# A change to a kernel

A Trainium2 kernel in Tile for eight cores. Each change is traced through the code before it is run; then its result is given, and at the end why.

## The inputs

From the reference program:

~~~python
D_MODEL = 1024
BATCH = 1
SEQ = 256
DEPTH = 2
CTX_LEN = 256
GRID_W = 64
EPS = 1e-6
N_MOD = 9
GROUP_W = 256
MIX_W = 4 * GROUP_W
FNET_HEADS = 4
FNET_HD = GROUP_W // FNET_HEADS
MLA_HEADS = 4
QK_NOPE = 64
QK_ROPE = 32
AXIS_ROPE = QK_ROPE // 2
V_HD = 64
Q_RANK = 192
KV_RANK = 128
ROPE_BASE = 10000.0
Q_BLOCK = 128
SGU_HEADS = 4
SGU_HD = GROUP_W // SGU_HEADS
SGU_CHUNK = 128
POOL_WINDOWS = (2, 4, 8, 16)
POOL_GROUPS = len(POOL_WINDOWS)
POOL_HD = GROUP_W // POOL_GROUPS
D_FF = 2816
OFF_F = 0
OFF_Q = OFF_F + GROUP_W
OFF_KV = OFF_Q + Q_RANK
OFF_KR = OFF_KV + KV_RANK
OFF_G = OFF_KR + QK_ROPE
OFF_P = OFF_G + 2 * GROUP_W
IN_W = OFF_P + GROUP_W
kernel_name = "hybrid_parallel_group_diffusion_block"
_drawn_inputs = setup_float32
def setup_float32(seed: int = 0) -> dict:
    key = jax.random.key(0)
    ks = iter(jax.random.split(key, 32))
    f32 = jnp.float32
    def nrm(shape, scale):
        return jax.random.normal(next(ks), shape, f32) * scale
    def gain(shape):
        return 1.0 + 0.1 * jax.random.normal(next(ks), shape, f32)
    n = DEPTH
    return {
        "x": nrm((BATCH, SEQ, D_MODEL), 1.0),
        "c": nrm((BATCH, D_MODEL), 1.0),
        "ctx": nrm((BATCH, CTX_LEN, D_MODEL), 1.0),
        "c_ctx": nrm((D_MODEL,), 1.0),
        "w_ada": nrm((n, D_MODEL, N_MOD * D_MODEL), 0.5 * D_MODEL ** -0.5),
        "b_ada": nrm((n, N_MOD * D_MODEL), 0.02),
        "g_ffn1": gain((n, D_MODEL)),
        "w13_ffn1": nrm((n, D_MODEL, 2 * D_FF), D_MODEL ** -0.5),
        "w2_ffn1": nrm((n, D_FF, D_MODEL), D_FF ** -0.5),
        "g_mix": gain((n, D_MODEL)),
        "w_in": nrm((n, D_MODEL, IN_W), D_MODEL ** -0.5),
        "w_fnet": nrm((n, FNET_HEADS, FNET_HD, FNET_HD), FNET_HD ** -0.5),
        "g_q": gain((n, Q_RANK)),
        "w_uq": nrm((n, Q_RANK, MLA_HEADS * (QK_NOPE + QK_ROPE)), Q_RANK ** -0.5),
        "g_kv": gain((n, KV_RANK)),
        "w_ukv": nrm((n, KV_RANK, MLA_HEADS * (QK_NOPE + V_HD)), KV_RANK ** -0.5),
        "g_sgu": gain((n, SGU_HEADS, SGU_HD)),
        "w_sgu": nrm((n, SGU_HEADS, SGU_CHUNK, SGU_CHUNK), SGU_CHUNK ** -0.5),
        "b_sgu": gain((n, SGU_HEADS, SGU_CHUNK)),
        "w_pool": nrm((n, POOL_GROUPS, POOL_HD, POOL_HD), POOL_HD ** -0.5),
        "s_pool": gain((n, GROUP_W)),
        "w_out": nrm((n, MIX_W, D_MODEL), MIX_W ** -0.5),
        "g_ffn2": gain((n, D_MODEL)),
        "w13_ffn2": nrm((n, D_MODEL, 2 * D_FF), D_MODEL ** -0.5),
        "w2_ffn2": nrm((n, D_FF, D_MODEL), D_FF ** -0.5),
        "g_final": gain((D_MODEL,)),
    }
def setup_float32(seed=0):
    import zlib
    import numpy as np
    out = dict(_drawn_inputs(seed))
    spreads = {}
    factors = {'ctx': 5.379,
     'g_q': 8.0,
     'g_kv': 8.0,
     'g_sgu': 3.531,
     'b_sgu': 3.822,
     's_pool': 3.063,
     'g_ffn2': 2.776}
    for name, (base, spread) in spreads.items():
        noise = np.random.default_rng([zlib.crc32(name.encode()), seed]).standard_normal(out[name].shape)
        drawn = base * np.exp(spread * noise) if base else spread * noise
        out[name] = jnp.asarray(drawn.astype(out[name].dtype))
    for name, factor in factors.items():
        out[name] = (out[name] * factor).astype(out[name].dtype)
    return out
def setup_inputs():
    return {k: jnp.asarray(v).astype(jnp.bfloat16) for k, v in setup_float32(0).items()}
~~~

## The kernel

This version passes the check below. Parts that the changes do not touch are left out, as marked.

~~~python
import numpy as np
import ml_dtypes
from concourse import mybir
import concourse.bass as bass
BF = mybir.dt.bfloat16
F32 = mybir.dt.float32
FR = mybir.dt.float32r
AF = mybir.ActivationFunctionType
OP = mybir.AluOpType
AX = mybir.AxisListType
EPS = 1e-6
BIG = 1e18
L = 256
FF = 352
GROUP = [list(range(8))]
W8 = ("core_a", "core_b", "hbm")
def input_shard_spec():
    return {
        "x": (None, W8, None),
        "ctx": (None, W8, None),
        "c": (None, W8),
        "c_ctx": (W8,),
        "w_ada": (None, W8, None),
        "w2_ffn1": (None, W8, None),
        "w2_ffn2": (None, W8, None),
    }
def _tables():
# ... lines 28 to 32 left out
    for half in range(2):
# ... lines 34 to 41 left out
        for half in range(2):
# ... lines 43 to 51 left out
    kt = np.concatenate([cs[0], cs[1]], 0).astype(np.float32)
    qt = np.zeros((2, 128, 2, 128), np.float32)
    qt[:, :64] = 1.0
    for half in range(2):
# ... lines 56 to 61 left out
    ii = np.concatenate([np.zeros((64, 64)), np.tile(np.eye(32), (2, 2))], 1).astype(np.float32)
    return dict(dft=dft_half.astype(bf), pool=pool.astype(bf), kt=kt, qt=qt, cd=cd.astype(bf),
                ii=ii, eye=np.eye(128).astype(bf))
def kernel(tc, ins, outs):
    nc = tc.nc
    out = outs[0]
    V, S, P, G, D = nc.vector, nc.scalar, nc.tensor, nc.gpsimd, nc.sync
    pid = nc.partition_id()
    h = pid % 4
    half = pid // 4
    tabs = {k: nc.inline_tensor(v, name=f"tab_{k}") for k, v in _tables().items()}
    STR = ("x", "c")
    SI = {"x": 0, "c": 1}
    with tc.sbuf_pool(name="cst", bufs=1) as cst, \
# ... lines 76 to 83 left out
        def bank(s, shape, dt=F32):
            return pools[s].tile(shape, dt, name=f"ps{s}", tag=f"ps{s}")
        def ctile(shape, dt, name):
            return cst.tile(shape, dt, name=name)
        def after(dma, inst):
            tc.add_manual_dep(dma.ins, inst.ins.name,
                              mybir.DependencyInfo(mybir.DependencyClass.Sync, mybir.DependencyReason.DATA),
                              reason="load pacing")
        pace = [None]
        def load(dst, src):
            d = D.dma_start(out=dst, in_=src)
            if pace[0] is not None:
                after(d, pace[0])
                pace[0] = None
        cc2 = ctile([128, 2], BF, "cc2")
        load(cc2[:, 0:1], ins["c"].rearrange("o p -> p o"))
        S.dma_start(out=cc2[:, 1:2], in_=ins["c_ctx"].rearrange("(p o) -> p o", o=1))
        ada_t = {}
        def load_ada(l, j):
            t = wts.tile([128, 3072], BF, name=f"ada{l}{j}", tag=f"ada{(l * 3 + j) % 2}")
            load(t[:], ins["w_ada"][l, :, j * 3072:(j + 1) * 3072])
            ada_t[l, j] = t
        load_ada(0, 0)
        xin = ctile([64, 1024], BF, "xin")
        S.dma_start(out=xin[0:32, :], in_=ins["x"][0])
        S.dma_start(out=xin[32:64, :], in_=ins["ctx"][0])
        eye = ctile([128, 128], BF, "eye")
        S.dma_start(out=eye[:], in_=tabs["eye"][:])
# ... lines 112 to 116 left out
        def load_gains():
            V.memset(stg[:], 0.0)
            for i, nme in enumerate(("g_mix", "g_ffn2")):
                load(stg[i * 16:(i + 1) * 16, :], ins[nme].rearrange("l (c p) -> (l c) p", p=128))
            load(stg[32:40, :], ins["g_final"].rearrange("(c p) -> c p", p=128))
            load(stg[40:42, :], ins["g_kv"][:, :])
            load(stg[42:44, :], ins["g_q"][:, 0:128])
            load(stg[44:46, 64:128], ins["g_q"][:, 128:192])
        def gains():
            ps = bank("c", [128, 48], BF)
            P.transpose(ps[:], stg[:], eye[0:48, 0:48])
            V.tensor_copy(vt[:, 16:64], ps[:])
        w13, w2, wst, wi, wo = {}, {}, {}, {}, {}
        def load_w13(l, f, k):
            if k == 0:
                w13[l, f] = wts.tile([128, 8, 2 * FF], BF, name=f"w13_{l}{f}", tag=f"w13_{(2 * l + f - 1) % 2}")
            src = ins[f"w13_ffn{f}"][l].rearrange("(c p) n -> p c n", p=128)
            load(w13[l, f][:, :, k * FF:(k + 1) * FF], src[:, :, bass.ds(pid * FF + k * 2816, FF)])
        def load_w2(l, f):
            t = wts.tile([128, 3, 1024], BF, name=f"w2_{l}{f}", tag=f"w2_{(2 * l + f - 1) % 2}")
            src = ins[f"w2_ffn{f}"][l]
            load(t[:, 0:2, :], src[0:256, :].rearrange("(c p) d -> p c d", p=128))
            load(t[0:96, 2, :], src[256:352, :])
            w2[l, f] = t
        tb = {}
        def load_tables():
            for nme, shape, dt, src in (
                ("kt", [64, 256], F32, tabs["kt"][:]),
                ("ii0", [64, 128], F32, tabs["ii"][:]),
                ("qt", [128, 2, 128], F32, tabs["qt"][bass.ds(half, 1)].rearrange("o p a b -> (o p) a b")),
                ("cd", [64, 128], BF, tabs["cd"][:]),
                ("dft", [128, 2, 2, 128], BF, tabs["dft"][bass.ds(half, 1)].rearrange("o p a b c -> (o p) a b c")),
                ("pool", [128, 2, 128], BF, tabs["pool"][bass.ds(pid, 1)].rearrange("o p a b -> (o p) a b")),
            ):
                t = ctile(shape, dt, f"t_{nme}")
                load(t[:], src)
                tb[nme] = t
        mp = {}
        def load_mix(l):
            t = wts.tile([128, 8, 608], BF, name=f"wst{l}", tag="wst")
            src = ins["w_in"][l].rearrange("(c p) n -> p c n", p=128)
            load(t[:, :, 0:352], src[:, :, 256:608])
            for o, b in ((352, 0), (416, 1120), (480, 608), (544, 864)):
                load(t[:, :, o:o + 64], src[:, :, bass.ds(h * 64 + b, 64)])
            wst[l] = t
            uq = wts.tile([128, 2, 96], BF, name=f"uqs{l}", tag="uqs")
            load(uq[:, 0, :], ins["w_uq"][l, 0:128, bass.ds(h * 96, 96)])
            load(uq[64:128, 1, :], ins["w_uq"][l, 128:192, bass.ds(h * 96, 96)])
            ukv = wts.tile([128, 128], BF, name=f"ukvs{l}", tag="ukvs")
            load(ukv[:], ins["w_ukv"][l, :, bass.ds(h * 128, 128)])
            sg = wts.tile([128, 128], BF, name=f"sg{l}")
            load(sg[:], ins["w_sgu"][l, bass.ds(h, 1)].rearrange("o p q -> (o p) q"))
            bs = wts.tile([128, 1], BF, name=f"bs{l}")
            load(bs[:], ins["b_sgu"][l, bass.ds(h, 1), :].rearrange("o p -> p o"))
            wf = wts.tile([64, 64], BF, name=f"wf{l}")
            load(wf[:], ins["w_fnet"][l, bass.ds(h, 1)].rearrange("o p q -> (o p) q"))
            wp = wts.tile([128, 64], BF, name=f"wp{l}")
            load(wp[64:128], ins["w_pool"][l, bass.ds(h, 1)].rearrange("o p q -> (o p) q"))
            sp = wts.tile([64, 1], BF, name=f"sp{l}")
            load(sp[:], ins["s_pool"][l:l + 1, bass.ds(h * 64, 64)].rearrange("o p -> p o"))
            gs = wts.tile([128, 64], BF, name=f"gs{l}")
            load(gs[:], ins["g_sgu"][l, bass.ds(h, 1), :].broadcast_to([128, 64]))
            mp[l] = dict(uqs=uq, ukvs=ukv, sg=sg, bs=bs, wf=wf, wp=wp, sp=sp, gs=gs)
        def load_wo(l):
            o = wts.tile([128, 2, 1024], BF, name=f"wo{l}", tag="wo")
            for g, (p0, k) in enumerate(((0, 0), (64, 0), (64, 1), (0, 1))):
                load(o[p0:p0 + 64, k, :], ins["w_out"][l, bass.ds(h * 64 + g * 256, 64), :])
            wo[l] = o
        load_w13(0, 1, 0)
        zero = ctile([128, 128], F32, "zero")
        V.memset(zero[:], 0.0)
        ones = {}
# ... lines 189 to 196 left out
        agb = {s: rcv.tile([128, 8, 8, 32], BF, name=f"ag_{s}") for s in STR}
        agm = {s: rcv.tile([128, 8, 8, 32], FR, name=f"agm_{s}") for s in STR}
        aab = {s: rcv.tile([128, 8, 8, 32], BF, name=f"aa_{s}") for s in STR}
        adb = {i: rcv.tile([128, 8, 48], F32, name=f"ad_{i}") for i in range(3)}
        allrcv = [t[:] for t in [*agb.values(), *agm.values(), *aab.values(), *adb.values()]]
        NSEM = 6 + 11 + 10 + 1
        with tc.collective(replica_groups=GROUP, shared_outs=allrcv, sems=NSEM) as cc:
            free = list(cc.sems)
            def bcast(dst, src, **pat):
                s = free.pop(0)
                inc = cc.remote_dma_broadcast_einops(dst, src, remote_sem=s, **pat)
                cc.wait_inc(s, inc, acquire=[dst])
            csil = ctile([128, 4], BF, "csil")
            cf = wrk.tile([128, 2], F32, name="cf")
            ce = wrk.tile([128, 2], F32, name="ce")
# ... lines 212 to 217 left out
            vt = ctile([128, 64], F32, "vt")
            bada = ctile([128, 2, 72], F32, "bada")
            mods = {}
            def ada_send(l, j):
                ps = bank("c", [128, 24, 4])
                for q in range(24):
                    P.matmul(ps[:, q, :], ada_t[l, j][:, q * 128:(q + 1) * 128], csil[:], start=True, stop=True)
                hi = wrk.tile([128, 24, 2], F32, name="adh")
                V.tensor_copy(hi[:], ps[:, :, 0:2])
                part = wrk.tile([128, 24, 2], F32, name="adp")
                inst = V.tensor_tensor(part[:], hi[:], ps[:, :, 2:4], OP.add)
                bcast(adb[j][:], part[:].rearrange("p a b -> p (a b)"), repeat="R p f -> S p R f")
                return inst
            def ada_recv(l, j):
                red = wrk.tile([128, 48], F32, name="adr")
                V.tensor_reduce(red[:], adb[j][:].rearrange("p r f -> p f r"), AX.X, OP.add)
                m = ctile([128, 24, 2], F32, f"mod{l}{j}")
                V.tensor_tensor(m[:], red[:].rearrange("p (a b) -> p a b", b=2),
                                bada[:, l, j * 24:(j + 1) * 24].unsqueeze(2).to_broadcast([128, 24, 2]), OP.add)
                gi = (j * 16 + l * 8)
                V.scalar_tensor_tensor(m[:, 8:16, :], m[:, 8:16, :], 1.0,
                                       vt[:, gi:gi + 8].unsqueeze(2).to_broadcast([128, 8, 2]), OP.add, OP.mult)
                if j != 1:
                    V.tensor_scalar(m[:, 16:24, :], m[:, 16:24, :], 0.5, None, OP.mult)
                for s in STR:
                    si = SI[s]
                    mods[l, j, s] = (m[:, 8:16, si], m[:, 0:8, si], m[:, 16:24, si])
            hs = {}
            def bc(ap):
                return ap.unsqueeze(2).to_broadcast([128, 8, 32])
            def rstd_of(s):
                sq = wrk.tile([128, 8, 32], BF, name=f"sq{s}")
                S.activation(sq[:], hs[s][:], AF.Square)
                yield
                ps = bank(s, [128, 32])
                for d in range(8):
                    P.matmul(ps[:], ones["d"][:], sq[:, d, :], start=(d == 0), stop=(d == 7))
                rs = wrk.tile([128, 32], F32, name=f"rs{s}")
                S.activation(rs[:], ps[:], AF.Ln, bias=cols[EPS][:, 0:1])
                S.activation(rs[:], rs[:], AF.Exp, scale=-0.5)
                return rs
            nrm = {}
            def norm_send(s, l, j):
                A, Bt, _ = mods[l, j, s]
                hA = wrk.tile([128, 8, 32], F32, name=f"hA{s}")
                V.tensor_tensor(hA[:], hs[s][:], bc(A), OP.mult)
                rs = yield from rstd_of(s)
                V.tensor_tensor(hA[:], hA[:], rs[:].unsqueeze(1).to_broadcast([128, 8, 32]), OP.mult)
                xn = wrk.tile([128, 8, 32], FR if j == 1 else BF, name=f"xn{j == 1}{s}")
                inst = V.tensor_tensor(xn[:], hA[:], bc(Bt), OP.add)
                dst = (agm if j == 1 else agb)[s]
                bcast(dst[:], xn[:], repeat="R p a b -> S p R a b")
                nrm[s] = dst
                return inst
            def reduce_add(s, own_half):
                ps = bank(s, [128, 8, 32])
                aa = aab[s][:]
                if own_half:
                    aa = aa[:, bass.ds(half * 4, 4)]
                nsl = 4 if own_half else 8
                for r in range(nsl):
                    P.matmul(ps[:], eye[:], aa[:, r], start=(r == 0), stop=(r == nsl - 1))
                V.tensor_tensor(hs[s][:], hs[s][:], ps[:], OP.add)
            def turn(s, l, j):
                reduce_add(s, j == 2)
                yield
                return (yield from norm_send(s, l, j))
            def ffn(s, l, f):
                gate = mods[l, 0 if f == 1 else 2, s][2]
                wa, wb, n = w13[l, f], w2[l, f], nrm[s]
                g = wrk.tile([128, 3, L], BF, name=f"g{s}")
                r = wrk.tile([128, 3, L], F32, name=f"r{s}")
                def up(ps, sz, k, m):
                    o = k * FF + m * 128
                    for d in range(8):
                        P.matmul(ps, wa[:, d, o:o + sz], n[:, :, d, :], start=(d == 0), stop=(d == 7))
                def sig(ps, rr):
                    S.activation(rr, ps, AF.Exp, scale=-1.0)
                    V.tensor_scalar(rr, rr, BIG, 1.0, OP.min, OP.add)
                    S.activation(rr, rr, AF.Ln)
                    S.activation(rr, rr, AF.Exp, scale=-1.0)
                    V.tensor_tensor(rr, ps, rr, OP.mult)
                pA = bank(s, [128, 2, L])
                up(pA[:, 0, :], 128, 0, 0)
                up(pA[:, 1, :], 128, 0, 1)
                sig(pA[:], r[:, 0:2])
                yield
                pC = bank(s, [128, 2, L])
                up(pC[:96, 0, :], 96, 0, 2)
                up(pC[:96, 1, :], 96, 1, 2)
                sig(pC[:96, 0, :], r[:96, 2])
                V.tensor_tensor(g[:96, 2, :], r[:96, 2], pC[:96, 1, :], OP.mult)
                yield
                pB = bank(s, [128, 2, L])
                up(pB[:, 0, :], 128, 1, 0)
                V.tensor_tensor(g[:, 0, :], r[:, 0], pB[:, 0, :], OP.mult)
                yield
                up(pB[:, 1, :], 128, 1, 1)
                V.tensor_tensor(g[:, 1, :], r[:, 1], pB[:, 1, :], OP.mult)
                yield
                part = wrk.tile([128, 8, 8, 32], BF, name=f"part{s}")
                for d in range(8):
                    if d % 2 == 0:
                        ps = bank(s, [128, 2, L])
                    for i, k in enumerate((2, 0, 1)):
                        kz = 128 if k < 2 else 96
                        P.matmul(ps[:, d % 2, :], wb[:kz, k, d * 128:(d + 1) * 128], g[:kz, k, :], start=(i == 0), stop=(i == 2))
                    src = ps[:, d % 2, :].rearrange("p (s t) -> p s t", t=32)
                    if d % 2 == 0:
                        S.activation(part[:, :, d, :], src, AF.Copy, scale=gate[:, d:d + 1])
                    else:
                        inst = V.tensor_scalar(part[:, :, d, :], src, gate[:, d:d + 1], None, OP.mult)
                bcast(aab[s][:], part[:], rearrange="R p S a b -> S p R a b")
                return inst
            ii = ctile([64, 128], FR, "iir")
            def conv_in(l, eng):
                w, t = wts.tile([128, 8, 640], FR, name=f"wi{l}", tag="wi"), wst[l]
# ... lines 335 to 339 left out
                for a in range(2):
                    sv, dv = 320 + a * 16, 160 + a * 16
                    eng(w[:, :, dv:dv + 8], t[:, :, sv + 8:sv + 16])
                    eng(w[:, :, dv + 8:dv + 16], t[:, :, sv:sv + 8])
                yield
                eng(w[:, :, 0:128], t[:, :, 0:128])
                yield
                for d0 in (0, 4):
                    q = slice(d0, d0 + 4)
                    eng(w[:, q, 384:640], t[:, q, 352:608])
                    yield
            def mix_setup(l):
                p = mp[l]
                if l == 0:
                    V.tensor_copy(ii[:], tb["ii0"][:])
                us = p["uqs"]
                uq = wts.tile([128, 2, 128], FR, name=f"uq{l}", tag="uq")
                for k, q0 in ((0, 0), (1, 64)):
                    V.tensor_copy(uq[q0:, k, 0:96], us[q0:, k, :])
                    for a in range(2):
                        sv, dv = 64 + a * 16, 96 + a * 16
                        V.tensor_copy(uq[q0:, k, dv:dv + 8], us[q0:, k, sv + 8:sv + 16])
                        V.tensor_copy(uq[q0:, k, dv + 8:dv + 16], us[q0:, k, sv:sv + 8])
                p["uq"] = uq
                ukv = wts.tile([128, 192], FR, name=f"ukv{l}", tag="ukv")
                V.tensor_copy(ukv[:, 0:64], p["ukvs"][:, 0:64])
                V.tensor_copy(ukv[:, 64:128], zero[:, 0:64])
                V.tensor_copy(ukv[:, 128:192], p["ukvs"][:, 64:128])
                p["ukv"] = ukv
                rt2 = float(np.sqrt(2.0))
                gq = wts.tile([128, 2], F32, name=f"gq{l}")
                V.tensor_scalar(gq[:, 0:1], vt[:, 58 + l:59 + l], rt2, None, OP.mult)
                V.tensor_scalar(gq[64:128, 1:2], vt[64:128, 60 + l:61 + l], rt2, None, OP.mult)
                p["gq"] = gq
                ps = bank("c", [128, 256])
                P.matmul(ps[:, 0:128], p["sg"][:], eye[:], start=True, stop=True)
                P.matmul(ps[0:64, 128:192], tb["cd"][:, 0:64], p["wf"][:], start=True, stop=True)
                P.matmul(ps[0:64, 192:256], tb["cd"][:, 64:128], p["wf"][:], start=True, stop=True)
                sgT = wts.tile([128, 128], BF, name=f"sgT{l}")
                V.tensor_copy(sgT[:], ps[:, 0:128])
                p["sgT"] = sgT
                cw = wts.tile([128, 192], BF, name=f"cw{l}")
# ... lines 382 to 385 left out
                bsf = wts.tile([128, 1], F32, name=f"bsf{l}")
                V.tensor_copy(bsf[:], p["bs"][:])
                p["bsf"] = bsf
                spf = wts.tile([64, 1], F32, name=f"spf{l}")
                V.tensor_copy(spf[:], p["sp"][:])
                p["spf"] = spf
            def lnexp(ps, n, add, tag):
                rs = wrk.tile([128, n], F32, name=f"mrs{tag}")
                S.activation(rs[:], ps, AF.Ln, bias=cols[add][:, 0:1])
                S.activation(rs[:], rs[:], AF.Exp, scale=-0.5)
                return rs
            kvs = {}
            def mix(s, l, kv_only=False):
                w, p, n = wi[l], mp[l], nrm[s]
                gate = mods[l, 1, s][2]
                own = n[:, bass.ds(half * 4, 4)]
                p1 = bank(s, [128, 2, L])
                for k, o in ((0, 256), (1, 128)):
                    for d in range(8):
                        P.matmul(p1[:, k, :], w[:, d, o:o + 128], n[:, :, d, :], start=(d == 0), stop=(d == 7))
                    if k == 0:
                        sq = wrk.tile([128, L], FR, name=f"kvsq{s}")
                        S.activation(sq[:], p1[:, 0, :], AF.Square)
                p2 = bank(s, [128, 512])
                pq, pf, pg = p2[:, 0:128], p2[:, 128:384], p2[:, 384:512]
                p3 = bank(s, [128, 512])
                kr = wrk.tile([64, L], FR, name=f"kr{s}")
                P.matmul(p3[:, 0:256], ones["kv"][:], sq[:], start=True, stop=True)
                rs = lnexp(p3[:, 0:256], L, EPS, f"kv{s}")
                if not kv_only:
                    for d in range(8):
                        P.matmul(pq, w[:, d, 0:128], own[:, :, d, :], start=(d == 0), stop=(d == 7))
                kz = 64 if s == "x" else 32
                if s == "x":
                    V.tensor_tensor(kr[:], p1[0:64, 1, :], tb["kt"][:], OP.mult)
                else:
                    V.tensor_copy(kr[0:32], p1[0:32, 1, :])
                cn = wrk.tile([128, L], FR, name=f"ckv{s}")
                V.scalar_tensor_tensor(cn[:], p1[:, 0, :], vt[:, 56 + l:57 + l], rs[:], OP.mult, OP.mult)
                if not kv_only:
                    q2 = wrk.tile([128, 128], F32, name=f"q2{s}")
                    S.copy(q2[64:128, :], p1[64:128, 1, bass.ds(half * 128, 128)])
                    qsq = wrk.tile([128, 2, 128], FR, name=f"qsq{s}")
                    cq = wrk.tile([128, 2, 128], FR, name=f"cq{s}")
                    S.activation(qsq[:, 0, :], pq, AF.Square)
                    S.activation(qsq[64:128, 1, :], q2[64:128], AF.Square)
                    V.tensor_scalar(cq[:, 0, :], pq, p["gq"][:, 0:1], None, OP.mult)
                    V.tensor_scalar(cq[64:128, 1, :], q2[64:128], p["gq"][64:128, 1:2], None, OP.mult)
                    for d in range(8):
                        P.matmul(pg, w[:, d, 512:640], own[:, :, d, :], start=(d == 0), stop=(d == 7))
                    x2 = wrk.tile([128, 128], F32, name=f"x2{s}")
                    S.activation(x2[:], pg, AF.Square)
                    P.matmul(p3[:, 256:384], ones["1"][:], qsq[:, 0, :], start=True, stop=False)
                    P.matmul(p3[:, 256:384], ones["1"][64:128, :], qsq[64:128, 1, :], start=False, stop=True)
                    tq = lnexp(p3[:, 256:384], 128, 192 * EPS, f"q{s}")
                    V.tensor_scalar(x2[:], x2[:], 0.044715, 1.0, OP.mult, OP.add)
                    V.tensor_tensor(x2[:], x2[:], pg, OP.mult)
                    S.activation(x2[:], x2[:], AF.Exp, scale=-2.0 * float(np.sqrt(2.0 / np.pi)))
                    V.tensor_tensor(tq[:], tq[:], tb["qt"][:, SI[s], :], OP.mult)
                    for d in range(8):
                        P.matmul(pf, w[:, d, 384:512], n[:, :, d, :], start=(d == 0), stop=(d == 7))
                yield
                p4 = bank(s, [128, 512])
                pk, pv, pu = p4[:, 0:256], p4[:, 256:384], p4[:, 384:512]
                P.matmul(pk, ii[0:kz, :], kr[0:kz, :], start=True, stop=False)
                P.matmul(pk, p["ukv"][:, 0:128], cn[:], start=False, stop=True)
                kT = wrk.tile([128, L], FR, name=f"kT{s}")
                S.copy(kT[:], pk)
                for t in range(2):
                    P.matmul(pv[:, t * 64:(t + 1) * 64], cn[:, t * 128:(t + 1) * 128], p["ukv"][:, 128:192], start=True, stop=True)
                vv = wrk.tile([128, 2, 64], BF, name=f"vv{s}")
                V.tensor_copy(vv[:], pv.rearrange("p (a b) -> p a b", a=2))
                kvs[s] = (kT, vv)
                if kv_only:
                    return
                P.matmul(pu, p["uq"][:, 0, :], cq[:, 0, :], start=True, stop=False)
                P.matmul(pu, p["uq"][64:128, 1, :], cq[64:128, 1, :], start=False, stop=True)
                qT = wrk.tile([128, 128], FR, name=f"qT{s}")
                V.tensor_tensor(qT[:], pu, tq[:], OP.mult)
                V.tensor_scalar(x2[:], x2[:], BIG, 1.0, OP.min, OP.add)
                zf = wrk.tile([128, L], BF, name=f"zf{s}")
                S.copy(zf[:], pf)
                S.activation(x2[:], x2[:], AF.Ln)
                S.activation(x2[:], x2[:], AF.Exp, scale=-1.0)
                gl = wrk.tile([128, 128], BF, name=f"gl{s}")
                V.tensor_tensor(gl[:], pg, x2[:], OP.mult)
                yield
                p5 = bank(s, [128, 512])
                pA = p5[:, 0:384].rearrange("p (a b) -> p a b", a=2)
                for t in range(2):
                    P.matmul(pA[:, t, :], zf[:, t * 128:(t + 1) * 128], p["cw"][:], start=True, stop=True)
                zA = wrk.tile([128, 2, 192], BF, name=f"zA{s}")
                V.tensor_copy(zA[:], pA)
                P.matmul(p5[:, 384:512], gl[:], eye[:], start=True, stop=True)
                gt = wrk.tile([128, 128], BF, name=f"gt{s}")
                S.copy(gt[:], p5[:, 384:512])
                vsq = wrk.tile([128, 64], F32, name=f"vsq{s}")
                vs = wrk.tile([128, 1], F32, name=f"vs{s}")
                S.activation(vsq[:], gt[:, 64:128], AF.Square, scale=0.125, accum_out=vs[:])
                rv = lnexp(vs[:], 1, EPS, f"v{s}")
                vn = wrk.tile([128, 64], BF, name=f"vn{s}")
                V.scalar_tensor_tensor(vn[:], gt[:, 64:128], rv[:, 0:1], p["gs"][:], OP.mult, OP.mult)
                yield
                keys = [kvs[s]] + ([kvs["c"]] if s == "x" else [])
                nk = len(keys) * 256
                nch = nk // 128
                p6 = bank(s, [128, 512])
                for i, (kT_, _) in enumerate(keys):
                    P.matmul(p6[:, i * 256:(i + 1) * 256], qT[:], kT_[:], start=True, stop=True)
                mx = wrk.tile([128, 1], F32, name=f"mx{s}")
                V.tensor_reduce(mx[:], p6[:, 0:nk], AX.X, OP.max, negate=True)
                pe = wrk.tile([128, 512], BF, name=f"pe{s}")
                sm = wrk.tile([128, 1], F32, name=f"sm{s}")
                S.activation(pe[:, 0:nk], p6[:, 0:nk], AF.Exp, bias=mx[:, 0:1], accum_out=sm[:])
                rc = wrk.tile([128, 1], F32, name=f"rc{s}")
                V.reciprocal(rc[:], sm[:])
                dg = wrk.tile([128, 128], BF, name=f"dg{s}")
                V.tensor_scalar(dg[:], eye[:], rc[:, 0:1], None, OP.mult)
                p8 = bank(s, [128, 512])
                py = p8[:, 0:256].rearrange("p (a b) -> p a b", a=2)
                pz = p8[:, 256:320]
                for t in range(2):
                    P.matmul(py[0:64, 1, :], zA[:, t, 128:192], tb["pool"][:, t, :], start=(t == 0), stop=(t == 1))
                P.matmul(pz, p["sgT"][:], vn[:], start=True, stop=True)
                for i in range(4):
                    t, k = i % 2, i // 2
                    P.matmul(py[0:64, 0, :], zA[:, t, k * 64:(k + 1) * 64], tb["dft"][:, t, k, :], start=(i == 0), stop=(i == 3))
                su = wrk.tile([128, 64], BF, name=f"su{s}")
                V.scalar_tensor_tensor(su[:], pz, p["bsf"][:, 0:1], gt[:, 0:64], OP.add, OP.mult)
                yield
                p7 = bank(s, [128, 4, 128])
                for i in range(nch):
                    P.matmul(p7[:, i, :], pe[:, i * 128:(i + 1) * 128], dg[:], start=True, stop=True)
                pT = wrk.tile([128, 4, 128], BF, name=f"pT{s}")
                S.copy(pT[:, 0:nch, :], p7[:, 0:nch, :])
                P.matmul(py[64:128, 1, :], su[:], eye[:], start=True, stop=True)
                yT = wrk.tile([128, 2, 128], BF, name=f"yT{s}")
                V.tensor_scalar(yT[0:64, 1, :], py[0:64, 1, :], p["spf"][:, 0:1], None, OP.mult)
                V.tensor_copy(yT[64:128, 1, :], py[64:128, 1, :])
                V.tensor_copy(yT[0:64, 0, :], py[0:64, 0, :])
                yield
                for i in range(nch):
                    P.matmul(py[64:128, 0, :], keys[i // 2][1][:, i % 2, :], pT[:, i, :], start=(i == 0), stop=(i == nch - 1))
                S.copy(yT[64:128, 0, :], py[64:128, 0, :])
                yield
                part = wrk.tile([128, 8, 8, 32], BF, name=f"part{s}")
                pv2 = part[:].rearrange("p (u s) d t -> p u s d t", u=2)
                for d in range(8):
                    if d % 4 == 0:
                        ps = bank(s, [128, 4, 128])
                    for i, k in enumerate((1, 0)):
                        P.matmul(ps[:, d % 4, :], wo[l][:, k, d * 128:(d + 1) * 128], yT[:, k, :], start=(i == 0), stop=(i == 1))
                    src = ps[:, d % 4, :].rearrange("p (s t) -> p s t", t=32).unsqueeze(1).to_broadcast([128, 2, 4, 32])
                    if d % 2 == 0:
                        S.activation(pv2[:, :, :, d, :], src, AF.Copy, scale=gate[:, d:d + 1])
                    else:
                        inst = V.tensor_scalar(pv2[:, :, :, d, :], src, gate[:, d:d + 1], None, OP.mult)
                bcast(aab[s][:], part[:], rearrange="R p S a b -> S p R a b")
                return inst
            def step(g):
                try:
                    next(g)
                except StopIteration as e:
                    return e.value
            def run(g):
                while True:
                    try:
                        next(g)
                    except StopIteration as e:
                        return e.value
            def acopy(o, i):
                S.copy(o, i)
            def vcopy(o, i):
                V.tensor_copy(o, i)
            pace[0] = ada_send(0, 0)
            load_w13(0, 1, 1)
            ps = bank("x", [128, 8, 64], BF)
            for d in range(8):
                P.transpose(ps[:, d, :], xin[:, d * 128:(d + 1) * 128], eye[0:64, 0:64])
            for s in STR:
                o = SI[s] * 32
                hs[s] = ctile([128, 8, 32], F32, f"h_{s}")
                V.tensor_copy(hs[s][:], ps[:, :, o:o + 32])
            ps = bank("c", [128, 16], BF)
            P.transpose(ps[:], stg1[:], eye[0:16, 0:16])
            V.tensor_copy(vt[:, 0:16], ps[:])
            for l in range(2):
                ps = bank("c", [128, 72], BF)
                P.transpose(ps[:], bstg[:, l, :], eye[0:72, 0:72])
                V.tensor_copy(bada[:, l, :], ps[:])
            ada_recv(0, 0)
            gs = {s: norm_send(s, 0, 0) for s in STR}
            for s in STR:
                step(gs[s])
            for s in STR:
                pace[0] = step(gs[s])
            load_w2(0, 1)
            load_gains()
            load_ada(0, 1)
            load_tables()
            load_mix(0)
            pace[0] = run(ffn("x", 0, 1))
            load_wo(0)
            load_ada(0, 2)
# ... lines 590 to 604 left out
            step(cv)
            pace[0] = run(f)
            load_w13(0, 2, 1)
            load_w2(0, 2)
            run(cv)
            mix_setup(0)
            t = turn("c", 0, 1)
# ... lines 612 to 614 left out
            step(t)
            mx = mix("x", 0)
            step(mx)
            ada_recv(0, 2)
            step(mx)
            step(mx)
            mc = mix("c", 0)
            step(mc)
            step(mc)
            step(mx)
            step(mc)
            step(mx)
            step(mc)
            step(mx)
            pace[0] = step(mx)
            load_ada(1, 0)
            load_mix(1)
            load_w13(1, 1, 0)
            step(mc)
            step(mc)
            pace[0] = step(mc)
            load_wo(1)
            load_w13(1, 1, 1)
            load_w2(1, 1)
            load_ada(1, 1)
            t = {s: turn(s, 0, 2) for s in STR}
            for _ in range(3):
                for s in STR:
                    step(t[s])
            ada_send(1, 0)
# ... lines 645 to 650 left out
            step(f)
            pace[0] = run(f)
            load_ada(1, 2)
            ada_send(1, 1)
# ... lines 655 to 663 left out
            step(cv)
            pace[0] = run(f)
            load_w13(1, 2, 0)
            load_w13(1, 2, 1)
            load_w2(1, 2)
            run(cv)
            ada_recv(1, 1)
            mix_setup(1)
# ... lines 672 to 677 left out
            step(t)
            run(f)
            f = ffn("c", 1, 1)
            step(f)
# ... lines 682 to 687 left out
            step(t)
            run(f)
            t = turn("c", 1, 1)
            step(t)
            ada_send(1, 2)
            step(t)
            step(t)
            mx = mix("x", 1)
            step(mx)
            step(mx)
            step(mx)
            ada_recv(1, 2)
            run(mix("c", 1, kv_only=True))
            run(mx)
            run(turn("x", 1, 2))
            run(ffn("x", 1, 2))
            reduce_add("x", False)
            g = rstd_of("x")
            step(g)
            hA = wrk.tile([128, 8, 32], F32, name="hAx")
            V.tensor_tensor(hA[:], hs["x"][:], bc(vt[:, 48:56]), OP.mult)
            rs = step(g)
            xo = wrk.tile([128, 8, 32], BF, name="xo")
            V.tensor_tensor(xo[:], hA[:], rs[:].unsqueeze(1).to_broadcast([128, 8, 32]), OP.mult)
# ... lines 712 to 715 left out
            ot = wrk.tile([128, 2, 128], BF, name="ot")
# ... lines 717 to 723 left out
~~~

## The check

Each version is built for the chip and then run in the instruction-level simulator with its race detector on. The run must end, and the outputs must be finite and agree with the reference within bounds. A version can fail by a data race, a semaphore race, a deadlock, NaN or inf, wrong values, a read of memory that it has not written, or a refusal by the build. The simulator fills memory that was never written with NaN and refuses most reads of bytes that still belong to an earlier tile. Tile gives a tile its slot at its first write; tiles of one tag take their slots in the order in which the code first writes them, while other ready work may be reordered; a deadlock over slots is found when the kernel is built.

## Change 1, to the kernel above

~~~diff
--- before.py
+++ after.py
@@ -308,13 +308,11 @@
                 sig(pC[:96, 0, :], r[:96, 2])
                 V.tensor_tensor(g[:96, 2, :], r[:96, 2], pC[:96, 1, :], OP.mult)
                 yield
-                pB = bank(s, [128, 2, L])
-                up(pB[:, 0, :], 128, 1, 0)
-                V.tensor_tensor(g[:, 0, :], r[:, 0], pB[:, 0, :], OP.mult)
-                yield
-                up(pB[:, 1, :], 128, 1, 1)
-                V.tensor_tensor(g[:, 1, :], r[:, 1], pB[:, 1, :], OP.mult)
-                yield
+                for m in range(2):
+                    pB = bank(s, [128, L])
+                    up(pB[:], 128, 1, m)
+                    V.tensor_tensor(g[:, m, :], r[:, m], pB[:], OP.mult)
+                    yield
                 part = wrk.tile([128, 8, 8, 32], BF, name=f"part{s}")
                 for d in range(8):
                     if d % 2 == 0:
@@ -322,11 +320,13 @@
                     for i, k in enumerate((2, 0, 1)):
                         kz = 128 if k < 2 else 96
                         P.matmul(ps[:, d % 2, :], wb[:kz, k, d * 128:(d + 1) * 128], g[:kz, k, :], start=(i == 0), stop=(i == 2))
-                    src = ps[:, d % 2, :].rearrange("p (s t) -> p s t", t=32)
-                    if d % 2 == 0:
-                        S.activation(part[:, :, d, :], src, AF.Copy, scale=gate[:, d:d + 1])
-                    else:
-                        inst = V.tensor_scalar(part[:, :, d, :], src, gate[:, d:d + 1], None, OP.mult)
+                    if d % 2 == 1:
+                        for e in (d - 1, d):
+                            src = ps[:, e % 2, :].rearrange("p (s t) -> p s t", t=32)
+                            if e % 2 == 0:
+                                S.activation(part[:, :, e, :], src, AF.Copy, scale=gate[:, e:e + 1])
+                            else:
+                                inst = V.tensor_scalar(part[:, :, e, :], src, gate[:, e:e + 1], None, OP.mult)
                 bcast(aab[s][:], part[:], rearrange="R p S a b -> S p R a b")
                 return inst
             ii = ctile([64, 128], FR, "iir")
@@ -386,8 +386,9 @@
                 bsf = wts.tile([128, 1], F32, name=f"bsf{l}")
                 V.tensor_copy(bsf[:], p["bs"][:])
                 p["bsf"] = bsf
-                spf = wts.tile([64, 1], F32, name=f"spf{l}")
-                V.tensor_copy(spf[:], p["sp"][:])
+                spf = wts.tile([128, 1], F32, name=f"spf{l}")
+                V.memset(spf[:], 1.0)
+                V.tensor_copy(spf[0:64], p["sp"][:])
                 p["spf"] = spf
             def lnexp(ps, n, add, tag):
                 rs = wrk.tile([128, n], F32, name=f"mrs{tag}")
@@ -399,72 +400,77 @@
                 w, p, n = wi[l], mp[l], nrm[s]
                 gate = mods[l, 1, s][2]
                 own = n[:, bass.ds(half * 4, 4)]
-                p1 = bank(s, [128, 2, L])
-                for k, o in ((0, 256), (1, 128)):
+                p1 = bank(s, [128, L])
+                for d in range(8):
+                    P.matmul(p1[:], w[:, d, 256:384], n[:, :, d, :], start=(d == 0), stop=(d == 7))
+                sq = wrk.tile([128, L], FR, name=f"kvsq{s}")
+                S.activation(sq[:], p1[:], AF.Square)
+                p1b = bank(s, [128, L])
+                for d in range(8):
+                    P.matmul(p1b[:], w[:, d, 128:256], n[:, :, d, :], start=(d == 0), stop=(d == 7))
+                kr = wrk.tile([64, L], FR, name=f"kr{s}")
+                kz = 64 if s == "x" else 32
+                if s == "x":
+                    V.tensor_tensor(kr[:], p1b[0:64, :], tb["kt"][:], OP.mult)
+                else:
+                    V.tensor_copy(kr[0:32], p1b[0:32, :])
+                if not kv_only:
+                    q2 = wrk.tile([128, 128], F32, name=f"q2{s}")
+                    S.copy(q2[64:128, :], p1b[64:128, bass.ds(half * 128, 128)])
+                    p2 = bank(s, [128, 512])
+                    pq, pf, pg = p2[:, 0:128], p2[:, 128:384], p2[:, 384:512]
                     for d in range(8):
-                        P.matmul(p1[:, k, :], w[:, d, o:o + 128], n[:, :, d, :], start=(d == 0), stop=(d == 7))
-                    if k == 0:
-                        sq = wrk.tile([128, L], FR, name=f"kvsq{s}")
-                        S.activation(sq[:], p1[:, 0, :], AF.Square)
-                p2 = bank(s, [128, 512])
-                pq, pf, pg = p2[:, 0:128], p2[:, 128:384], p2[:, 384:512]
-                p3 = bank(s, [128, 512])
-                kr = wrk.tile([64, L], FR, name=f"kr{s}")
-                P.matmul(p3[:, 0:256], ones["kv"][:], sq[:], start=True, stop=True)
-                rs = lnexp(p3[:, 0:256], L, EPS, f"kv{s}")
+                        P.matmul(pq, w[:, d, 0:128], own[:, :, d, :], start=(d == 0), stop=(d == 7))
+                p3 = bank(s, [128, L])
+                P.matmul(p3[:], ones["kv"][:], sq[:], start=True, stop=True)
+                rs = lnexp(p3[:], L, EPS, f"kv{s}")
+                cn = wrk.tile([128, L], FR, name=f"ckv{s}")
+                V.scalar_tensor_tensor(cn[:], p1[:], vt[:, 56 + l:57 + l], rs[:], OP.mult, OP.mult)
                 if not kv_only:
                     for d in range(8):
-                        P.matmul(pq, w[:, d, 0:128], own[:, :, d, :], start=(d == 0), stop=(d == 7))
-                kz = 64 if s == "x" else 32
-                if s == "x":
-                    V.tensor_tensor(kr[:], p1[0:64, 1, :], tb["kt"][:], OP.mult)
-                else:
-                    V.tensor_copy(kr[0:32], p1[0:32, 1, :])
-                cn = wrk.tile([128, L], FR, name=f"ckv{s}")
-                V.scalar_tensor_tensor(cn[:], p1[:, 0, :], vt[:, 56 + l:57 + l], rs[:], OP.mult, OP.mult)
-                if not kv_only:
-                    q2 = wrk.tile([128, 128], F32, name=f"q2{s}")
-                    S.copy(q2[64:128, :], p1[64:128, 1, bass.ds(half * 128, 128)])
+                        P.matmul(pg, w[:, d, 512:640], own[:, :, d, :], start=(d == 0), stop=(d == 7))
+                    for d in range(8):
+                        P.matmul(pf, w[:, d, 384:512], n[:, :, d, :], start=(d == 0), stop=(d == 7))
                     qsq = wrk.tile([128, 2, 128], FR, name=f"qsq{s}")
                     cq = wrk.tile([128, 2, 128], FR, name=f"cq{s}")
+                    S.activation(qsq[64:128, 1, :], q2[64:128], AF.Square)
                     S.activation(qsq[:, 0, :], pq, AF.Square)
-                    S.activation(qsq[64:128, 1, :], q2[64:128], AF.Square)
-                    V.tensor_scalar(cq[:, 0, :], pq, p["gq"][:, 0:1], None, OP.mult)
-                    V.tensor_scalar(cq[64:128, 1, :], q2[64:128], p["gq"][64:128, 1:2], None, OP.mult)
-                    for d in range(8):
-                        P.matmul(pg, w[:, d, 512:640], own[:, :, d, :], start=(d == 0), stop=(d == 7))
                     x2 = wrk.tile([128, 128], F32, name=f"x2{s}")
                     S.activation(x2[:], pg, AF.Square)
-                    P.matmul(p3[:, 256:384], ones["1"][:], qsq[:, 0, :], start=True, stop=False)
-                    P.matmul(p3[:, 256:384], ones["1"][64:128, :], qsq[64:128, 1, :], start=False, stop=True)
-                    tq = lnexp(p3[:, 256:384], 128, 192 * EPS, f"q{s}")
+                    V.tensor_scalar(cq[64:128, 1, :], q2[64:128], p["gq"][64:128, 1:2], None, OP.mult)
+                    V.tensor_scalar(cq[:, 0, :], pq, p["gq"][:, 0:1], None, OP.mult)
                     V.tensor_scalar(x2[:], x2[:], 0.044715, 1.0, OP.mult, OP.add)
                     V.tensor_tensor(x2[:], x2[:], pg, OP.mult)
-                    S.activation(x2[:], x2[:], AF.Exp, scale=-2.0 * float(np.sqrt(2.0 / np.pi)))
-                    V.tensor_tensor(tq[:], tq[:], tb["qt"][:, SI[s], :], OP.mult)
-                    for d in range(8):
-                        P.matmul(pf, w[:, d, 384:512], n[:, :, d, :], start=(d == 0), stop=(d == 7))
                 yield
                 p4 = bank(s, [128, 512])
                 pk, pv, pu = p4[:, 0:256], p4[:, 256:384], p4[:, 384:512]
+                if not kv_only:
+                    p3b = bank(s, [128, 128])
+                    P.matmul(p3b[:], ones["1"][:], qsq[:, 0, :], start=True, stop=False)
+                    P.matmul(p3b[:], ones["1"][64:128, :], qsq[64:128, 1, :], start=False, stop=True)
+                    tq = lnexp(p3b[:], 128, 192 * EPS, f"q{s}")
+                    V.tensor_tensor(tq[:], tq[:], tb["qt"][:, SI[s], :], OP.mult)
+                    S.activation(x2[:], x2[:], AF.Exp, scale=-2.0 * float(np.sqrt(2.0 / np.pi)))
+                    V.tensor_scalar(x2[:], x2[:], BIG, 1.0, OP.min, OP.add)
+                    zf = wrk.tile([128, L], BF, name=f"zf{s}")
+                    S.copy(zf[:], pf)
                 P.matmul(pk, ii[0:kz, :], kr[0:kz, :], start=True, stop=False)
                 P.matmul(pk, p["ukv"][:, 0:128], cn[:], start=False, stop=True)
+                for t in range(2):
+                    P.matmul(pv[:, t * 64:(t + 1) * 64], cn[:, t * 128:(t + 1) * 128], p["ukv"][:, 128:192], start=True, stop=True)
+                if not kv_only:
+                    P.matmul(pu, p["uq"][:, 0, :], cq[:, 0, :], start=True, stop=False)
+                    P.matmul(pu, p["uq"][64:128, 1, :], cq[64:128, 1, :], start=False, stop=True)
                 kT = wrk.tile([128, L], FR, name=f"kT{s}")
                 S.copy(kT[:], pk)
-                for t in range(2):
-                    P.matmul(pv[:, t * 64:(t + 1) * 64], cn[:, t * 128:(t + 1) * 128], p["ukv"][:, 128:192], start=True, stop=True)
                 vv = wrk.tile([128, 2, 64], BF, name=f"vv{s}")
-                V.tensor_copy(vv[:], pv.rearrange("p (a b) -> p a b", a=2))
                 kvs[s] = (kT, vv)
                 if kv_only:
+                    V.tensor_copy(vv[:], pv.rearrange("p (a b) -> p a b", a=2))
                     return
-                P.matmul(pu, p["uq"][:, 0, :], cq[:, 0, :], start=True, stop=False)
-                P.matmul(pu, p["uq"][64:128, 1, :], cq[64:128, 1, :], start=False, stop=True)
                 qT = wrk.tile([128, 128], FR, name=f"qT{s}")
                 V.tensor_tensor(qT[:], pu, tq[:], OP.mult)
-                V.tensor_scalar(x2[:], x2[:], BIG, 1.0, OP.min, OP.add)
-                zf = wrk.tile([128, L], BF, name=f"zf{s}")
-                S.copy(zf[:], pf)
+                V.tensor_copy(vv[:], pv.rearrange("p (a b) -> p a b", a=2))
                 S.activation(x2[:], x2[:], AF.Ln)
                 S.activation(x2[:], x2[:], AF.Exp, scale=-1.0)
                 gl = wrk.tile([128, 128], BF, name=f"gl{s}")
@@ -474,11 +480,11 @@
                 pA = p5[:, 0:384].rearrange("p (a b) -> p a b", a=2)
                 for t in range(2):
                     P.matmul(pA[:, t, :], zf[:, t * 128:(t + 1) * 128], p["cw"][:], start=True, stop=True)
-                zA = wrk.tile([128, 2, 192], BF, name=f"zA{s}")
-                V.tensor_copy(zA[:], pA)
                 P.matmul(p5[:, 384:512], gl[:], eye[:], start=True, stop=True)
                 gt = wrk.tile([128, 128], BF, name=f"gt{s}")
                 S.copy(gt[:], p5[:, 384:512])
+                zA = wrk.tile([128, 2, 192], BF, name=f"zA{s}")
+                V.tensor_copy(zA[:], pA)
                 vsq = wrk.tile([128, 64], F32, name=f"vsq{s}")
                 vs = wrk.tile([128, 1], F32, name=f"vs{s}")
                 S.activation(vsq[:], gt[:, 64:128], AF.Square, scale=0.125, accum_out=vs[:])
@@ -519,14 +525,11 @@
                 pT = wrk.tile([128, 4, 128], BF, name=f"pT{s}")
                 S.copy(pT[:, 0:nch, :], p7[:, 0:nch, :])
                 P.matmul(py[64:128, 1, :], su[:], eye[:], start=True, stop=True)
-                yT = wrk.tile([128, 2, 128], BF, name=f"yT{s}")
-                V.tensor_scalar(yT[0:64, 1, :], py[0:64, 1, :], p["spf"][:, 0:1], None, OP.mult)
-                V.tensor_copy(yT[64:128, 1, :], py[64:128, 1, :])
-                V.tensor_copy(yT[0:64, 0, :], py[0:64, 0, :])
-                yield
                 for i in range(nch):
                     P.matmul(py[64:128, 0, :], keys[i // 2][1][:, i % 2, :], pT[:, i, :], start=(i == 0), stop=(i == nch - 1))
-                S.copy(yT[64:128, 0, :], py[64:128, 0, :])
+                yT = wrk.tile([128, 2, 128], BF, name=f"yT{s}")
+                V.tensor_scalar(yT[:, 1, :], py[:, 1, :], p["spf"][:, 0:1], None, OP.mult)
+                S.copy(yT[:, 0, :], py[:, 0, :])
                 yield
                 part = wrk.tile([128, 8, 8, 32], BF, name=f"part{s}")
                 pv2 = part[:].rearrange("p (u s) d t -> p u s d t", u=2)
@@ -535,11 +538,13 @@
                         ps = bank(s, [128, 4, 128])
                     for i, k in enumerate((1, 0)):
                         P.matmul(ps[:, d % 4, :], wo[l][:, k, d * 128:(d + 1) * 128], yT[:, k, :], start=(i == 0), stop=(i == 1))
-                    src = ps[:, d % 4, :].rearrange("p (s t) -> p s t", t=32).unsqueeze(1).to_broadcast([128, 2, 4, 32])
-                    if d % 2 == 0:
-                        S.activation(pv2[:, :, :, d, :], src, AF.Copy, scale=gate[:, d:d + 1])
-                    else:
-                        inst = V.tensor_scalar(pv2[:, :, :, d, :], src, gate[:, d:d + 1], None, OP.mult)
+                    if d % 4 == 3:
+                        for e in range(d - 3, d + 1):
+                            src = ps[:, e % 4, :].rearrange("p (s t) -> p s t", t=32).unsqueeze(1).to_broadcast([128, 2, 4, 32])
+                            if e % 2 == 0:
+                                S.activation(pv2[:, :, :, e, :], src, AF.Copy, scale=gate[:, e:e + 1])
+                            else:
+                                inst = V.tensor_scalar(pv2[:, :, :, e, :], src, gate[:, e:e + 1], None, OP.mult)
                 bcast(aab[s][:], part[:], rearrange="R p S a b -> S p R a b")
                 return inst
             def step(g):
@@ -625,14 +630,11 @@
             step(mc)
             step(mx)
             step(mc)
-            step(mx)
-            pace[0] = step(mx)
+            pace[0] = run(mx)
             load_ada(1, 0)
             load_mix(1)
             load_w13(1, 1, 0)
-            step(mc)
-            step(mc)
-            pace[0] = step(mc)
+            pace[0] = run(mc)
             load_wo(1)
             load_w13(1, 1, 1)
             load_w2(1, 1)
~~~

### Trace

1. Hunks in the diff's order.
 - ffn, pB: one `[128, 2, L]` bank becomes two `[128, L]` banks of tag `ps{s}`, in a loop over `m`.
 - ffn, down projection: evacuation of `ps` moves from after each `d` to after each odd `d`.
 - mix_setup: `spf` grows from `[64, 1]` to `[128, 1]`, with a memset to 1.0 and a copy over `[0:64]`.
 - mix, projections: `p1` splits into `p1` and `p1b`, `p3` into `p3` and `p3b`; pq, pg, pf, `x2`, `tq`, `zf` and `vv` are reordered around the first `yield`.
 - mix, zA: its copy moves after `gt`.
 - mix, yT: four evacuations become two over 128 partitions, and one `yield` goes.
 - mix, output: `ps` is evacuated after every fourth `d`.
 - Driver: `step(mx)` pairs and `step(mc)` triples become `run(mx)` and `run(mc)`.

2. ffn pB. For m=0, `up(pB[:], 128, 1, 0)` uses o = 352, columns 352..479; for m=1, o = 480, columns 480..607. The old calls had the same (k, m). Output is 256 fp32 = 1024 B, within one bank. `V.tensor_tensor(g[:, m, :], r[:, m], pB[:], OP.mult)` has one PSUM input. Yields stay at four, so the omitted driver lines that step `f` meet the same stages. `g[:, 0]`, `g[:, 1]` and `g[:96, 2]` are all written before the down matmuls.

3. ffn evacuation. At d=0 a bank is taken and half 0 written; at d=1 half 1 is written, then e=0 goes by ScalarE and e=1 by VectorE; at d=7, e=6 and e=7. Could d=1's `start=True` damage half 0? The Trainium skill's PSUM page says such a matmul clears has_written bits over the bank, not data, and half 0's three-matmul group has ended with i=2. So half 0 is read intact. ScalarE and VectorE read one bank here, a collision if simultaneous; both read one tile, and Tile serializes two engines on the same bank within a tensor. `inst` is set at e=7, as before. All eight `d` planes of `part` are written before `bcast`.

4. spf. `V.memset(spf[:], 1.0)` writes all 128 rows, then `V.tensor_copy(spf[0:64], p["sp"][:])` overwrites 64 rows from a `[64, 1]` tile loaded by `load_mix`. Both writes and the later reader touch one tile, so they are ordered. Rows 64..127 hold 1.0. Four bytes per partition were already reserved on every partition for the old tile.

5. Slots in mix. The pool's buffer count is in left-out lines, so live ranges decide. First writes run: p1, p1b, p2, p3, p3b, p4, p5, p6, p8, p7, ps, ps. `p4 = bank(...)` stands before p3b, but p3b is written first and gets its slot first. Could some first write need a slot whose release comes later? At p3: p1 (until `cn`) and p2 are live, p1b's readers `kr` and `q2` already stand above. At p3b: p1 is released by `cn`, p3 by `rs`; only p2 remains live. At p4: only p2. At p5: p2's last read is `gl`, p4's are `kT`, `qT`, `vv`, all earlier. At p6 only p5 precedes, with `zA` and `gt` already issued. At p7: p8 lives until `yT`. At the final ps: p8's readers are written above. At most three banks per stream must coexist. The old order already needed p1, p2 and p3 together, since p3 was written before `cn` read p1. No cycle arises. The two streams have separate tags.

6. Bits within p2. Groups pq (8 matmuls), pg (8), pf (8) each close before the next `start=True`; the clears cost nothing because no open group is interrupted. The pq readers (`qsq[:, 0]`, `cq[:, 0]`) now come after pf's writes, to other columns: pq 0..127, pf 128..383, pg 384..511. Data survives. In p4, pk closes with two matmuls, then pv t=0, t=1, then pu; again sequential. p3b is `qsq[:, 0]` with start and `qsq[64:128, 1]` with stop, nothing between them in that bank.

7. Moved reads in mix. `q2[64:128]` is written from `p1b[64:128, bass.ds(half * 128, 128)]`, with 256 columns and half at most 1, so 128+128 stays inside. `kr` takes `p1b[0:64]` for x, `p1b[0:32]` for c, and the pk matmul reads `kr[0:kz]`, 64 or 32. `w[:, d, 256:384]` and `128:256` match the old offsets (0,256), (1,128).
 `x2` chain: square, affine, times pg, Exp, min/add, Ln, Exp, times pg: same order as before. `tq` is written by `lnexp(p3b[:], 128, 192 * EPS, ...)` and scaled by `qt` before `qT`. `zf` is written before the yield and read in the next stage.

8. kv_only. No p2, `q2`, p3b, `x2` or `cq`; `kT` and `vv` are written, and `vv` copied inside `if kv_only:` before `return`. In the other path `kvs[s]` is set a little before the `vv` copy, but the copy is issued before the next yield. Attention reads it stages later. Closed by `V.tensor_copy(vv[:], pv.rearrange(...))` on both paths.

9. yT. `py[:, 1, :]` needs rows 0..63 from the zA/pool pair and rows 64..127 from `P.matmul(py[64:128, 1, :], su[:], ...)`; both precede the read. `py[:, 0, :]` needs rows 0..63 from the dft group and 64..127 from the value group, now issued before `S.copy(yT[:, 0, :], ...)`. Does a `start=True` in rows 64..127 break rows 0..63? Bits clear per quadrant and no group is open there; data is untouched. Is another group opened within the nch-matmul value group? None stands between i=0 and i=nch-1. pz, columns 256..319, was read into `su` beforehand. Multiplying rows 64..127 by 1.0 equals the old copy.

10. Output loop. At d=3 the evacuation runs e=0..3 and at d=7 e=4..7; `e % 4` selects the quarter. Each 128-column group is complete. Odd e sets `inst`; last is e=7.

11. Generator counts. mix now has five yields, six calls. mx gets 1, then 2, 3 after `ada_recv(0, 2)`; mc 1, 2; mx 4; mc 3; mx 5; mc 4; `run(mx)` makes call 6 and returns `inst`. mx's fourth call reads `kvs["c"]`, set in mc's second call, earlier. `run(mc)` makes 5 and 6. In layer 1, three steps, then the kv_only run, then `run(mx)`: same stage boundaries. `load_wo(1)` follows `run(mc)`, so all reads of the old `wo` tile are issued before the new first write.

12. Cross-core reuse. The receive buffer `agm[s]` may be rewritten once this core's `part` reaches its peers. Every projection read feeds `part`: p1 through `cn`, p1b through `kr` and `q2`, pq through `qT`, pg through `gl`, pf through `zf`. No read became unattached, and no `bcast` or semaphore was added.

13. Weighing: conv_in, part of mix_setup and the pool sizes are left out, but nothing changed leans on unseen values. The riskiest new access is the 128-row read of `py[:, 1, :]` with `spf`; `V.memset(spf[:], 1.0)` and the `su` matmul close it. Next is slot order for p3b before p4, closed by `cn` reading p1 earlier. A pass is the forecast.

Verdict before the run: it passes the check (chance of passing: 91 in 100).

### Result

The version failed with a data race.

~~~text
concourse.bass_interp.WorkerRaceCondition: Worker process crashed during simulation: 1 (exit code 1), 2 (exit code 1), 3 (exit code 1), 4 (exit code 1), 5 (exit code 1), 6 (exit code 1), 7 (exit code 1), 8 (exit code 1)
Worker 1 raised bass_rust.PsumBankConflict: PSUM bank conflict (core 0): PE WRITE(psx_799) and the earlier PE WRITE(psx_799) both use PSUM bank 2, partitions 0-31, and nothing orders them: the earlier instruction is PE instruction #602 and engine PE is only synchronized with PE instructions through #599. PSUM collision: two Tensor Engine matmuls from different row tiles (stationary operands at SBUF partitions 0 and 64, tiling mode 64x128) write the same PSUM bank quadrant (partitions 0-127 and 0-127) without ordering. The PE array runs different row tiles of one tiling mode concurrently; on tr [cut]
Prior Instruction I-811 :  PE Matmult out=[dt.float32@psx_799_set:[[512, 128], [1, 256]]] in=[dt.float32r@krx_747_set:[[256, 64], [1, 256]], dt.float32r@iir_174_set:[[128, 64], [1, 128]]] start_tensor_calc=True stop_tensor_calc=False tile_size=(64, 128) tile_position=(0, 0)  layer=timed_kernel
Current Instruction I-816 :  PE Matmult out=[dt.float32@psx_799_set+384:[[512, 128], [1, 128]]] in=[dt.float32r@cqx_784_set+16512:[[256, 64], [1, 128]], dt.float32r@uq0_632_set+16512:[[256, 64], [1, 128]]] start_tensor_calc=False stop_tensor_calc=True tile_size=(64, 128) tile_position=(64, 0)  update:S[PE_88]+=6 layer=timed_kernel
Prior Instruction Traceback:
File "kernel.py", line 624, in kernel
step(mx)
File "kernel.py", line 552, in step
next(g)
File "kernel.py", line 457, in mix
P.matmul(pk, ii[0:kz, :], kr[0:kz, :], start=True, stop=False)
~~~

## Trying a fix

The message names two TensorE writes to `p4`'s bank. Prior I-811, PE instruction #602, is the first `pk` matmul, `ii[0:kz]` at row tile (0, 0). Current I-816 is the second `pu` matmul, `uq` rows 64..127 at (64, 0), offset 384. Both run as 64x128 tiles, and PE is synchronized only through #599. The explanation's tail is cut. Before the change, `S.copy(kT[:], pk)` followed `pk`, and the `pv` matmuls waited for that read of their bank, so `pk` had finished. The change issues `pk`, `pv` and `pu` before any evacuation, leaving queue order alone; step 6 weighed only bits. A repair must put a completed cross-engine read before `pu`. Moving the `kT` copy there needs no extra bank. Other printed multi-matmul banks hold no second partial row tile.

~~~diff
--- before.py
+++ after.py
@@ -459,9 +459,9 @@
                 for t in range(2):
                     P.matmul(pv[:, t * 64:(t + 1) * 64], cn[:, t * 128:(t + 1) * 128], p["ukv"][:, 128:192], start=True, stop=True)
+                kT = wrk.tile([128, L], FR, name=f"kT{s}")
+                S.copy(kT[:], pk)
                 if not kv_only:
                     P.matmul(pu, p["uq"][:, 0, :], cq[:, 0, :], start=True, stop=False)
                     P.matmul(pu, p["uq"][64:128, 1, :], cq[64:128, 1, :], start=False, stop=True)
-                kT = wrk.tile([128, L], FR, name=f"kT{s}")
-                S.copy(kT[:], pk)
                 vv = wrk.tile([128, 2, 64], BF, name=f"vv{s}")
                 kvs[s] = (kT, vv)
~~~

The ScalarE copy waits for `pk` and, in the same bank, for `pv`; the first `pu` matmul waits for the copy. The second follows it in the queue, so the row tile at 0 has completed before the one at 64 starts. No tile, bank or semaphore is added, and the first-write order of tiles stays. The remaining risk is a second fault that this race hid, for example in the merged `yT` reads; it looks small. Chance of passing: 90 in 100.

The patched version passed the check.

The run bears out the cause and shows no second fault. The patched version was not run on a chip. The `kT` copy supplies a real wait, so the patch cures the fault. It gives up the chance for the `pu` matmuls to start before that copy; the rest of the change stays. "A repair must put a completed cross-engine read before `pu`" is too strict: a PSUM tile of its own for `pu` would also do.

## Why change 1 failed

The Trainium skill's PSUM page gives the rule: two matmuls from different row tiles of one tiling mode must not write the same bank quadrant unless ordered. Different columns do not help. Before the change the `vv` copy, too, stood ahead of `pu` and gave a second such wait.

Chip harm is unclear (not run). The skill page reports error 1004 or wrong sums for such row-tile writes, but also says matmuls start and complete in program order. Four full-height matmuls lie between, and no run here shows whether they separate the pair on a chip.

The trace in hindsight. Step 6 went wrong: "In p4, pk closes with two matmuls, then pv t=0, t=1, then pu; again sequential." It took PE program order as enough, without listing each matmul's stationary start partition and height.

No step listed the waits that went when the two copies moved. Step 8 followed `vv` only to its later readers, and step 12 only the cross-core buffers.

Step 13 then ranked the `py` read and the p3b slot as the riskiest places, and passed over the row tiles in p4. The patched version kept both of those and passed. The recounted stage numbers in step 11 and column ranges in step 7 hold.

To carry over. When a change moves a PSUM copy past later matmuls into the same bank, or adds a matmul there, list the start partition and height of each matmul's stationary operand there. If two are different row tiles of one mode and write a common quadrant, check that some wait, such as that copy, still orders them, or give each row tile its own PSUM tile.
